# A change to a kernel

A Trainium2 kernel in raw Bass. Each change is traced through the code before it is run; then its result is given, and at the end why.

## The inputs

From the reference program:

~~~python
D_MODEL = 1024
BATCH = 1
SEQ = 256
DEPTH = 2
N_A = DEPTH // 2
N_B = DEPTH - N_A
N_DENSE = (DEPTH + 1) // 2
N_MOE = DEPTH // 2
N_MEM = 256
M_HEADS = 4
M_HEAD_DIM = 64
M_W = M_HEADS * M_HEAD_DIM
A_HEADS = 4
A_QK_DIM = 96
A_V_DIM = 192
A_CHUNK = 64
A_QK_W = A_HEADS * A_QK_DIM
A_V_W = A_HEADS * A_V_DIM
A_IN = 2 * A_QK_W + 2 * A_V_W + 2 * A_HEADS + M_W
MIX_A = A_V_W + M_W
B_HEADS = 6
Q_LORA = 384
KV_LORA = 256
QK_NOPE = 128
QK_ROPE = 64
V_HEAD = 128
B_QK_HEAD = QK_NOPE + QK_ROPE
B_IN = Q_LORA + M_W
MIX_B = B_HEADS * V_HEAD + M_W
ROPE_THETA = 10000.0
Q_BLOCK = 128
D_FF = 3584
N_EXPERTS = 8
TOP_K = 2
EPS = 1e-6
kernel_name = "yoco_mlstm_mla_memory_moe_block"
~~~

The reference program's inputs, by name, type and shape:

~~~text
x: float32 [1, 256, 1024]
mem: float32 [1, 256, 1024]
positions: int32 [1, 256]
a_norm: float32 [1, 1024]
a_w_in: float32 [1, 1024, 2568]
a_gate_bias: float32 [1, 8]
a_head_norm: float32 [1, 768]
a_w_out: float32 [1, 1024, 1024]
b_norm: float32 [1, 1024]
b_w_in: float32 [1, 1024, 640]
b_q_a_norm: float32 [1, 384]
b_w_uq: float32 [1, 384, 1152]
b_q_head_norm: float32 [1, 192]
b_w_out: float32 [1, 1024, 1024]
kv_norm: float32 [1024]
w_dkv: float32 [1024, 320]
kv_a_norm: float32 [256]
w_ukv: float32 [256, 1536]
k_head_norm: float32 [192]
mem_norm: float32 [2, 1024]
mem_w_kv: float32 [2, 1024, 512]
mem_q_norm: float32 [2, 64]
mem_k_norm: float32 [2, 64]
ffn_norm: float32 [2, 1024]
dense_w_gate_up: float32 [1, 1024, 7168]
dense_w_down: float32 [1, 3584, 1024]
moe_router: float32 [1, 1024, 8]
moe_w_gate_up: float32 [1, 8, 1024, 7168]
moe_w_down: float32 [1, 8, 3584, 1024]
~~~

## The kernel

This version passes the check below. Parts that the changes do not touch are left out, as marked.

~~~python
from contextlib import ExitStack
import numpy as np
import concourse.bass as bass
from concourse import mybir
ALU = mybir.AluOpType
ACT = mybir.ActivationFunctionType
AX = mybir.AxisListType
F32 = mybir.dt.float32
FR = mybir.dt.float32r
I32 = mybir.dt.int32
U32 = mybir.dt.uint32
P = 128
EPS = 1e-6
SLOTS = 6
SLOT = 2048
POOL_COLS = 384
CUTS = 3
CAP = 128
NEG = -float(2.0 ** 100)
ROPE_THETA = 10000.0
def build(nc, T, out):
    SEQ, D = T["x"].shape[1:]
    NT = SEQ // P
    KD = D // P
    NMEM = T["mem"].shape[1]
    AH = T["a_gate_bias"].shape[1] // 2
    AV = T["a_head_norm"].shape[1] // AH
    MH, MD = 4, T["mem_q_norm"].shape[1]
    MW = MH * MD
    AIN = T["a_w_in"].shape[2]
    AQ = (AIN - 2 * AH * AV - 2 * AH - MW) // (2 * AH)
    QL = T["b_q_a_norm"].shape[1]
    KVL = T["kv_a_norm"].shape[0]
    QKH = T["b_q_head_norm"].shape[1]
    BH = T["b_w_uq"].shape[2] // QKH
    ROPE = T["w_dkv"].shape[1] - KVL
    NOPE = QKH - ROPE
    VH = T["w_ukv"].shape[1] // BH - NOPE
    FF = T["dense_w_down"].shape[1]
    NE = T["moe_router"].shape[2]
    KF = FF // P
    HR = ROPE // 2
    assert NT == 2 and KD == 8 and NMEM == SEQ and MW == 256 and AH == 4 and BH == 6 and NOPE == P and VH == P
    PASSES = -(-SEQ // CAP)
    x_d, mem_d = T["x"][0], T["mem"][0]
    def rows(w):
        return w.rearrange("(k p) n -> p k n", p=P)
    def cols(w, a, b):
        return rows(w)[:, :, a:b]
# ... lines 50 to 53 left out
    HD = D // 2
# ... lines 55 to 61 left out
    FB = 2 * P
    NB = FF // FB
    PER = 3 * NB
    KH = KD // 2
    W = 2 * FB
    FFN = [("gu", 0, 0), ("gu", 0, 1)]
# ... lines 68 to 71 left out
    def gu_item(b):
        return max(3 * b - 1, 0)
    def dn_item(b):
        return min(3 * b + 4, PER - 1)
    def ffn_parts(gu, dn, n):
        kind, b, h = FFN[n]
        if kind == "gu":
            return [(cols(gu, g * FF + b * FB, g * FF + (b + 1) * FB)[:, h * KH:(h + 1) * KH, :],
                     KH, slice(0, KH), slice(g * FB, (g + 1) * FB)) for g in range(2)]
        return [(rows(dn)[:, 2 * b + kk:2 * b + kk + 1, :], 2, slice(kk, kk + 1), slice(0, D)) for kk in range(2)]
# ... lines 82 to 88 left out
    NS = len(stream)
# ... lines 90 to 102 left out
    BASE_FILLS = fills
    EXPERT_FILLS = 32 * PER // SLOTS
    assert place[FFN0] == 0
    with ExitStack() as ctx:
        def sb(name, shape, dt=F32):
            return ctx.enter_context(nc.sbuf_tensor(name, shape, dt))
        sems = {}
        def S(name):
            if name not in sems:
                sems[name] = ctx.enter_context(nc.semaphore(name))
            return sems[name]
        PS = ctx.enter_context(nc.psum_tensor("PS", [P, 8, 512], F32))
# ... lines 115 to 119 left out
        hhi = sb("hhi", [P, 2, SEQ], FR)
        hlo = sb("hlo", [P, 2, SEQ], FR)
# ... lines 122 to 131 left out
        before = sb("before", [P, P])
        sel = sb("sel", [AH, AH, P])
        NG = 7 * KD + avw // P + QL // P + KVL // P + 4
# ... lines 135 to 153 left out
        def carve(at, *shape):
            n = int(np.prod(shape))
            v = arena[:, at:at + n]
            if len(shape) == 1:
                return v
            names = "abcd"[:len(shape)]
            return v.rearrange(f"p ({' '.join(names)}) -> p {' '.join(names)}",
                               **{c: s for c, s in zip(names, shape)})
# ... lines 162 to 168 left out
        VW = AV + 1
# ... lines 170 to 199 left out
        qTr = xflat[0:ROPE, 0:BH * SEQ].rearrange("p (h s) -> p h s", h=BH)
        vF = mix[:, :, :].rearrange("p a b -> p (a b)")[:, 0:NT * BH * VH].rearrange("p (t h b) -> p t h b", t=NT, b=VH)
        Pb = carve(5760, BH, 384)
        PT = carve(0, BH, 384)
        o = 2 * NT * FB
        Sx = carve(o, NT, CAP); o += NT * CAP
        combe = carve(o, NT); o += NT
        zeros = carve(o, P); o += P
        gate = carve(o, 1); o += 1
        g1row = arena[0:1, o:o + D]; o += D
        xe_ = slice(0, CAP)
        yhi, ylo = xhi[:, :, P:2 * P], xlo[:, :, P:2 * P]
        G = hhi[:, :, P:2 * P]
        NC = (PASSES + 1) * NE
        iota = carve(o, CAP); o += CAP
        iotai = arena[:, o:o + CAP].bitcast(I32); o += CAP
        lg = carve(o, NT, NE); o += NT * NE
        m8 = carve(o, NT, 8); o += NT * 8
        idxf = carve(o, NT, 8); o += NT * 8
        idx8 = arena[:, o:o + NT * 8].bitcast(U32).rearrange("p (a b) -> p a b", a=NT); o += NT * 8
        oh1 = carve(o, NT, NE); o += NT * NE
        oh2 = carve(o, NT, NE); o += NT * NE
        chosen = carve(o, NT, NE); o += NT * NE
        keys = carve(o, NT, NC); o += NT * NC
        combs = carve(o, NT, NC); o += NT * NC
        gt2 = carve(o, 16); o += 16
        assert o <= 9728
        cnt_i = sb("cnt_i", [P, 1], I32)
        NORMS = ["mem", "x0", "mk0", "mk1", "mq0", "hm", "x1", "x2", "ckv", "cq", "mq1", "kh", "qh", "x3"]
        nidx = {n: i for i, n in enumerate(NORMS)}
        def nat(v, W):
            return v.rearrange("p a (h w) -> p a h w", w=W)
        nview = {
            "mem": (memS, memS, D), "x0": (xres[:, :, :], xn[:, :, :], D),
            "mk0": (nat(kS[:, 0], MD), None, MD), "mk1": (nat(kS[:, 1], MD), None, MD),
            "mq0": (nat(mqS, MD), None, MD), "hm": (nat(mix[:, :, 0:avw], AV), None, AV),
            "x1": (xres[:, :, :], xn[:, :, :], D), "x2": (xres[:, :, :], xn[:, :, :], D),
            "ckv": (zS[:, :, 0:KVL], None, KVL), "cq": (cqS, None, QL), "mq1": (nat(mqS1, MD), None, MD),
            "kh": (kF, None, QKH), "qh": (qF, None, QKH), "x3": (xres[:, :, :], xn[:, :, :], D),
        }
        OWN_SUMS = ("mem", "x0", "x1", "x2", "kh", "qh", "x3")
        squares_no, m = {}, 0
        for name in NORMS:
            m += name not in OWN_SUMS
            squares_no[name] = m
        def sums(name):
            return sumsq[:, nidx[name] % 2, :]
        def groups(name):
            v = nview[name][0]
            return int(np.prod(v.shape[1:-1]))
        def shaped(tile, name):
            v = nview[name][0]
            t = tile[:, 0:groups(name)]
            if len(v.shape) == 4:
                t = t.rearrange("p (a b) -> p a b", a=v.shape[1])
            return t
        def sq_of(name):
            v = nview[name][0]
            n = int(np.prod(v.shape[1:]))
            at = {"hm": 2048, "mk0": 9728, "mk1": 9728, "mq0": 9728}.get(name, 9472)
            assert at + n <= arena.shape[1]
            base = arena[:, at:at + n]
            if len(v.shape) == 4:
                return base.rearrange("p (a b c) -> p a b c", a=v.shape[1], b=v.shape[2])
            return base.rearrange("p (a b) -> p a b", a=v.shape[1])
        def bcast(ap, n):
            return bass.AP(ap.tensor, ap.offset, [list(d) for d in ap.ap] + [[0, n]])
# ... lines 267 to 274 left out
        TR = [
            ("mem", memS, 0, [(memT[:, 0], "mem0"), (memT[:, 1], "mem1")]),
            ("x0", xn, 4, [(xT, "a_norm")]),
            ("mix0", mix, 0, [(xT, "head")]),
            ("x1", xn, 0, []),
            ("x2", xn, 0, [(xTk, "kv_norm"), (xT, "b_norm")]),
            ("mix1", mix, 0, [(xT, None)]),
# ... lines 282 to 284 left out
        block = ctx.enter_context(nc.Block())
        UNITS = [(kind, t, g) for kind in ("kv", "q") for t in range(NT) for g in range(BH // 2)]
        UNITS = [(kind, t, g, u % 8) for u, (kind, t, g) in enumerate(UNITS)]
        KQT = [(full[:, 2 * g:2 * g + 2, :], n, 0) for a, b in ((kTn, kTr), (qTn, qTr))
               for full, n in ((a, P), (b, ROPE)) for g in range(BH // 2)]
        KQT = [(dst, n, u % 8) for u, (dst, n, _) in enumerate(KQT)]
        PTB = [6, 7, 0, 1, 2]
        REST = range(2, NB - 2, 2)
        def count(i, per_ffn, r, per_block, const):
            if r is not None:
                const = r * (2 * per_block) + const
            return const if i is None else i * per_ffn + const
        def cuts_before(i):
            return 0 if i is None else PER
        def blocks_before(i):
            return 0 if i is None else NB
        def items_before(i):
            return FFN0 if i is None else NS
        def cut_item(b):
            return [n for n in (3 * b + 1, 3 * b + 2) if n < PER]
        def k_gain(name, g, k):
            if g is None or (g == "head" and k >= avw // P):
                return None
            return gains[:, gcol[g] + k:gcol[g] + k + 1]
        def through(name):
            return item[name] + 1
        @block.sync
        def _(sp):
            def fill_big(h, view):
                k, n = view.shape[1:]
                sp.dma_start(ring[:, h * SLOT:h * SLOT + k * n].rearrange("p (k n) -> p k n", k=k), view).then_inc(S(f"slot_full{h}"), 16)
            def fill_ffn(h, gu, dn, n):
                for view, k, ks, ns in ffn_parts(gu, dn, n):
                    dst = ring[:, h * SLOT:(h + 1) * SLOT].rearrange("p (k n) -> p k n", k=k)
                    sp.dma_start(dst[:, ks, ns], view).then_inc(S(f"slot_full{h}"), 16)
# ... lines 320 to 340 left out
            for n, (name, view) in enumerate(stream):
                if n < 3:
                    continue
                for m in before_it[n]:
                    if stream[m][1] is None:
                        sp.wait_ge(S("lows"), m - FFN0 + 1)
                        sp.wait_ge(S("pool_lows"), m - FFN0 + 1)
# ... lines 348 to 353 left out
            def load_experts(p):
                with sp.Fori(0, NE) as e:
                    gu = T["moe_w_gate_up"][0][bass.ds(e, 1), :, :].rearrange("e d n -> (e d) n")
                    dn = T["moe_w_down"][0][bass.ds(e, 1), :, :].rearrange("e d n -> (e d) n")
                    i = p * NE + e
                    for n in range(PER):
                        sp.wait_ge(S("lows"), i * PER + (PER + n - SLOTS + 1))
                        sp.wait_ge(S("pool_lows"), i * PER + (PER + n - SLOTS + 1))
                        fill_ffn((E0 + n) % SLOTS, gu, dn, n)
            sp.wait_ge(S("through"), NS)
            sp.dma_start(g1row, T["ffn_norm"][1:2]).then_inc(S("g1_in"), 16)
            sp.wait_ge(S("routed"), 1)
            passes = sp.value_load(cnt_i[0:1, 0:1], min_val=1, max_val=PASSES)
            with sp.Fori(0, passes) as p:
                load_experts(p)
            for t in range(NT):
# ... lines 370 to 373 left out
        def _(pool):
# ... lines 375 to 381 left out
            n = [0]
            def rstd_of(name):
                e, g = nidx[name], groups(name)
                if e > 1:
                    pool.wait_ge(S("scaled"), e - 1)
                pool.wait_ge(S("sums"), e + 1)
                pool.tensor_scalar(meansq[:, e % 2, 0:g], sums(name)[:, 0:g], EPS, None, ALU.add).then_inc(S("mean_eps"), 1)
                pool.wait_ge(S("mean_eps"), e + 1)
                pool.tensor_tensor(rstd[:, e % 2, 0:g], meansq[:, e % 2, 0:g], nhalf[:, 0:g], ALU.pow).then_inc(S("rstds"), 1)
            rstd_of("mem")
            rstd_of("x0")
            pool.memset(mask_kq[:, :], 0.0).then_inc(c, 1)
            pool.memset(mask_qk[:, :], 0.0).then_inc(c, 1)
# ... lines 395 to 401 left out
                               pattern=[[1, P]], channel_multiplier=-1).then_inc(c, 1)
            pool.affine_select(out=sel[:, :, :], in_=sel[:, :, :], compare_op=ALU.not_equal, fill=1.0, base=0,
                               pattern=[[-1, AH], [0, P]], channel_multiplier=1).then_inc(c, 1)
            rstd_of("mk0")
            rstd_of("mk1")
            rstd_of("mq0")
            inv = (1.0 / np.float32(ROPE_THETA) ** (np.arange(0, ROPE, 2, dtype=np.float32) / np.float32(ROPE))
                   ).astype(np.float32)
            for j in range(HR):
                last = pool.memset(invf[:, j:j + 1], float(inv[j]))
            last.then_inc(S("freqs"), 1)
            rstd_of("hm")
            rstd_of("x1")
            def lo_of(i, n, r=None):
                pool.wait_ge(S("highs"), count(i, PER, r, 3, cuts_before(i) + n + 1))
                h = ((E0 if i is not None else 0) + n) % SLOTS
                m = SLOT - POOL_COLS
                pool.tensor_tensor(wlo[:, n % CUTS, m:SLOT], ring[:, h * SLOT + m:(h + 1) * SLOT], whi[:, n % CUTS, m:SLOT].bitcast(F32),
                                   ALU.subtract).then_inc(S("pool_lows"), 1)
            def swiglu(i):
                with pool.Fori(0, PER // SLOTS) as r:
                    for n in range(SLOTS):
                        lo_of(i, n, r)
            swiglu(None)
            for name in ("x2", "ckv", "cq", "mq1", "kh", "qh"):
                rstd_of(name)
            rstd_of("x3")
            pool.iota(iotai, pattern=[[1, CAP]], base=0, channel_multiplier=0).then_inc(S("iota_i"), 1)
            pool.wait_ge(S("iota_i"), 1)
            pool.tensor_copy(iota, iotai).then_inc(S("iota"), 1)
            pool.memset(gate, 0.0).then_inc(S("zeros"), 1)
            pool.memset(zeros, 0.0).then_inc(S("zeros"), 1)
            pool.wait_ge(S("routed"), 1)
            passes = pool.value_load(cnt_i[0:1, 0:1], min_val=1, max_val=PASSES)
            with pool.Fori(0, passes) as p:
                with pool.Fori(0, NE) as e:
                    swiglu(p * NE + e)
        @block.scalar
        def _(act):
            def square(name):
                e, (v, dst, w) = nidx[name], nview[name]
                if e > 1:
                    act.wait_ge(S("rstds"), e - 1)
                if name not in OWN_SUMS:
                    if squares_no[name] > 1:
                        act.wait_ge(S("sums"), e)
                    nc.scalar.activation(sq_of(name), v, ACT.Square, scale=float(w) ** -0.5).then_inc(S("squares"), 1)
                    return
                n = groups(name) * w
                junk = {"mem": arena[:, 2048:2048 + n], "kh": whi[:, 0:2, :].rearrange("p a b -> p (a b)")[:, 0:n],
                        "qh": wlo[:, 0:2, :].rearrange("p a b -> p (a b)")[:, 0:n]}.get(name, xflat)
                for g in range(groups(name)):
                    last = nc.scalar.activation(junk[:, g * w:(g + 1) * w], v[:, g], ACT.Square, scale=float(w) ** -0.5, accum_out=sums(name)[:, g:g + 1])
                last.then_inc(S("sums"), 1)
            def y_high():
                nc.scalar.activation(yhi, PS[:, 4:6, :].rearrange("p a (k n) -> p (a k) n", n=P), ACT.Copy,
                                     scale=gate[:, 0:1]).then_inc(S("y_high"), 1)
            def x_high(i):
                act.wait_ge(S("gathered"), i + 1)
                nc.scalar.activation(xhi[:, :, xe_], PS[:, 6:8, :].rearrange("p a (k n) -> p (a k) n", n=CAP),
                                     ACT.Copy).then_inc(S("xhi_ready"), 1)
            def hi_of(i, n, r=None):
                const = items_before(i) + n - CUTS + 1
                if i is not None or n >= CUTS or r is not None:
                    act.wait_ge(S("through"), count(i, PER, r, 3, const))
                h = ((E0 if i is not None else 0) + n) % SLOTS
                base = filled_at[FFN0 + n] if i is None else BASE_FILLS[h] + 32 * (n // SLOTS + 1)
                if r is not None:
                    base = r * 32 + base
                act.wait_ge(S(f"slot_full{h}"), base if i is None else i * EXPERT_FILLS + base)
                nc.scalar.activation(whi[:, n % CUTS, :], ring[:, h * SLOT:(h + 1) * SLOT], ACT.Copy).then_inc(S("highs"), 1)
            def block(i, b, nt, r=None):
                for n in cut_item(b):
                    hi_of(i, n, r)
                if b == 0 and i is not None:
                    act.wait_ge(S("through"), count(i, PER, r, 3, NS))
                    y_high()
                act.wait_ge(S("through"), count(i, PER, r, 3, items_before(i) + gu_item(b) + 2))
                nc.scalar.activation(sil[:, 0:nt], PS[:, 0:nt, 0:FB], ACT.Silu).then_inc(S("silu"), 1)
                if 3 * b + 3 < PER:
                    hi_of(i, 3 * b + 3, r)
                if b == NB - 1 and i is not None:
                    x_high(i + 1)
                act.wait_ge(S("h_turned"), count(i, NB, r, 1, blocks_before(i) + b + 1))
                src = PS[:, 3, :].rearrange("p (a s) -> p a s", a=2)
                nc.scalar.activation(hhi[:, :, 0:nt * P], src[:, :, 0:nt * P], ACT.Copy).then_inc(S("h_high"), 1)
            def swiglu(i, nt):
                hi_of(i, 0)
                for b in (0, 1):
                    block(i, b, nt)
                with act.Fori(0, len(REST)) as r:
                    for b in (2, 3):
                        block(i, b, nt, r)
                for b in (NB - 2, NB - 1):
                    block(i, b, nt)
            def evict(name):
                i, (_, _, bank, dsts) = tidx[name], TR[tidx[name]]
                for b in (0, 2):
                    act.wait_ge(S("transposed"), 4 * i + b + 1)
                    for dst, g in dsts:
                        for k in (2 * b, 2 * b + 1):
                            s = k_gain(name, g, k)
                            last = nc.scalar.activation(dst[:, k, :], PS[:, bank + b, (k % 2) * SEQ:(k % 2 + 1) * SEQ], ACT.Copy,
                                                        scale=1.0 if s is None else s)
                    last.then_inc(S("evicted_even"), 1)
            def mem_softmax(l, bank):
# ... lines 508 to 516 left out
                for b in range(2):
                    act.wait_ge(S("mem_pt"), 4 * l + 2 * b + 1)
                    nc.scalar.activation(mPT[:, b, 0:2].rearrange("p h m q -> p (h m q)"), PS[:, 2 * b, :],
                                         ACT.Copy).then_inc(S("mem_pt_even"), 1)
            act.wait_ge(S("mem_in"), 16)
            square("mem")
# ... lines 523 to 527 left out
            for l in range(2):
                act.wait_ge(S("through"), through(f"memkv{l}"))
                act.wait_ge(S("transposed"), 4)
                nc.scalar.activation(kS[:, l], PS[:, 2 * l:2 * l + 2, 0:MW], ACT.Copy).then_inc(S("kS"), 1)
                nc.scalar.activation(memv[:, l], PS[:, 2 * l:2 * l + 2, MW:2 * MW], ACT.Copy).then_inc(S("memv"), 1)
            act.wait_ge(S("kS"), 2)
            square("mk0")
# ... lines 535 to 538 left out
            nc.scalar.activation(gf, PS[0:AH, 4, SEQ:2 * SEQ], ACT.Identity, bias=bias_f[:, :]).then_inc(S("gate_in"), 1)
            nc.scalar.activation(mqS, PS[:, 5, :].rearrange("p (t n) -> p t n", t=NT), ACT.Copy).then_inc(S("mqS"), 1)
            act.wait_ge(S("gate_abs"), 1)
            nc.scalar.activation(gt, gt, ACT.Exp, scale=-1.0).then_inc(S("gate_exp"), 1)
# ... lines 543 to 547 left out
            for b in range(2):
                last = nc.scalar.activation(qT[0:AQ, 2 * b:2 * b + 2, :], PS[0:AQ, 6 + b, :].rearrange("p (h s) -> p h s", h=2), ACT.Copy)
            last.then_inc(S("qT"), 1)
            for half in range(2):
# ... lines 552 to 555 left out
            act.wait_ge(S("gate_m"), 1)
            nc.scalar.activation(gem, gm, ACT.Exp, scale=-1.0).then_inc(S("gate_em"), 1)
            act.wait_ge(S("gN"), 1)
            for h in range(AH):
                act.wait_ge(S("decay_arg"), h + 1)
                for s0, c0, c1 in ((0, 0, SEQ), (1, SEQ, SEQ + P)):
                    last = nc.scalar.activation(Dm[:, h, c0:c1], PS[:, h, c0:c1], ACT.Exp, bias=gN[:, 0, s0, h:h + 1])
                last.then_inc(S("decay"), 1)
            mem_softmax(0, 4)
            act.wait_ge(S("h_out"), 1)
            square("hm")
            evict("mix0")
            act.wait_ge(S("x_sum"), 1)
            square("x1")
            for k in range(KD):
                if k % 2 == 0:
                    act.wait_ge(S("transposed"), 4 * tidx["x1"] + k // 2 + 1)
                last = nc.scalar.activation(xhi[:, k, :], PS[:, k // 2, (k % 2) * SEQ:(k % 2 + 1) * SEQ], ACT.Copy,
                                            scale=k_gain("x1", "ffn0", k))
                if k % 2 == 1:
                    last.then_inc(S("x1_high"), 1)
            swiglu(None, NT)
            act.wait_ge(S("x_sum"), 2)
            square("x2")
            act.wait_ge(S("angles"), 1)
# ... lines 581 to 583 left out
            act.wait_ge(S("through"), through("dkv"))
            nc.scalar.activation(zS, PS[:, 4:6, 0:KVL + ROPE], ACT.Copy).then_inc(S("zS"), 1)
            act.wait_ge(S("through"), through("cq"))
            nc.scalar.activation(cqS, PS[:, 6:8, 0:QL], ACT.Copy).then_inc(S("cqS"), 1)
            act.wait_ge(S("through"), through("mq"))
            nc.scalar.activation(mqS1, PS[:, 0, :].rearrange("p (t n) -> p t n", t=NT), ACT.Copy).then_inc(S("mqS"), 1)
            act.wait_ge(S("zS"), 1)
            square("ckv")
# ... lines 592 to 595 left out
            for u, (kind, t, g, bank) in enumerate(UNITS):
                if u % 6 == 5:
                    act.wait_ge(S("through"), through("ukv" if u == 5 else "uq"))
                else:
                    act.wait_ge(S("unit"), u + 1 - u // 6)
                if kind == "kv":
                    src = PS[:, bank, :].rearrange("p (h a n) -> p h a n", h=2, a=2)
                    kdst = kF.rearrange("p (t h) n -> p t h n", t=NT)[:, t, 2 * g:2 * g + 2, 0:NOPE]
                    nc.scalar.activation(kdst, src[:, :, 0], ACT.Copy)
                    last = nc.scalar.activation(vF[:, t, 2 * g:2 * g + 2], src[:, :, 1], ACT.Copy)
                else:
                    dst = qF.rearrange("p (t h) n -> p t h n", t=NT)[:, t, 2 * g:2 * g + 2]
                    last = nc.scalar.activation(dst, PS[:, bank, 0:2 * QKH].rearrange("p (h n) -> p h n", h=2), ACT.Copy)
                last.then_inc(S("unit_out"), 1)
                if u == 5:
# ... lines 611 to 615 left out
            for u, (dst, rws, bank) in enumerate(KQT):
                if u % 2 == 0:
                    act.wait_ge(S("kq_t"), u + 1)
                    nc.scalar.activation(dst, PS[0:rws, bank, :].rearrange("p (h s) -> p h s", h=2), ACT.Copy).then_inc(S("kq_even"), 1)
            act.wait_ge(S("att_max"), 1)
            for h in range(BH):
# ... lines 622 to 625 left out
            for u, bank in enumerate(PTB):
                if u % 2 == 0:
                    act.wait_ge(S("att_pt"), u + 1)
                    n = min(512, BH * 384 - 512 * u)
                    nc.scalar.activation(PT.rearrange("p a b -> p (a b)")[:, 512 * u:512 * u + n], PS[:, bank, 0:n],
                                         ACT.Copy).then_inc(S("att_pt_even"), 1)
            mem_softmax(1, 4)
            evict("mix1")
# ... lines 634 to 641 left out
            with act.Fori(0, passes) as p:
                with act.Fori(0, NE) as e:
                    swiglu(p * NE + e, 1)
            act.wait_ge(S("through"), passes * (NE * PER) + NS)
            y_high()
        @block.tensor
        def _(pe):
            mm = nc.tensor.matmul
            def tr(dst, src):
                return nc.tensor.transpose(dst, src, ident[0:src.shape[0], 0:src.shape[0]])
            def slot(name, *shape):
                n = item[name]
                pe.wait_ge(S(f"slot_full{place[n]}"), filled_at[n])
                at = place[n] * SLOT
                return ring[:, at:at + int(np.prod(shape))].rearrange("p (k n) -> p k n", k=shape[0])
            def transposes(name):
                _, src, bank, _ = TR[tidx[name]]
                for b in range(4):
                    for k in (2 * b, 2 * b + 1):
                        for t in range(NT):
                            last = tr(PS[:, bank + b, (k % 2) * SEQ + t * P:(k % 2) * SEQ + (t + 1) * P], src[:, t, k * P:(k + 1) * P])
                    last.then_inc(S("transposed"), 1)
            def evicted(name):
                n = 2 * sum(1 for t in TR[:tidx[name] + 1] if t[3])
                pe.wait_ge(S("evicted_even"), n)
                pe.wait_ge(S("evicted_odd"), n)
            def natural(banks, src, w, n, nk=KD, c0=0):
                for t in range(NT):
                    bank, at = banks[t]
                    for k in range(nk):
                        last = mm(PS[:, bank, at:at + n], lhsT=src[:, k, t * P:(t + 1) * P], rhs=w[:, k, c0:c0 + n],
                                  start=(k == 0), stop=(k == nk - 1))
                return last
            def mem_attention(l, kT_, qT_, q_sem, q_val):
                pe.wait_ge(S(q_sem), q_val)
                pe.wait_ge(S("memkT"), 2)
                for par in range(2):
                    for t in range(NT):
                        for pair in range(2):
                            last = mm(PS[:, 4 + 2 * t + par, pair * 256:(pair + 1) * 256],
                                      lhsT=qT_[par * MD:(par + 1) * MD, pair, t * P:(t + 1) * P],
                                      rhs=kT_[par * MD:(par + 1) * MD, pair, :], start=True, stop=True)
                last.then_inc(S("mem_scores"), 1)
# ... lines 685 to 700 left out
            def project_out(names):
                for hh, name in enumerate(names):
                    w = slot(name, KD, HD)
                    natural([(4 + hh, 0), (6 + hh, 0)], xT, w, HD).then_inc(S("through"), 1)
            pe.wait_ge(S("ident"), 1)
            pe.wait_ge(S("scaled"), nidx["mem"] + 1)
# ... lines 707 to 719 left out
            for half in range(2):
                for k in range(KD):
                    mm(PS[0:AH, 4, half * SEQ:(half + 1) * SEQ], lhsT=w[:, k, half * AH:(half + 1) * AH], rhs=xT[:, k, :],
                       start=(k == 0), stop=(k == KD - 1))
            natural([(5, 0), (5, MW)], xT, w, MW, c0=2 * AH).then_inc(S("through"), 1)
            for name, bank in (("q", 6), ("k", 0)):
                if name == "k":
# ... lines 727 to 790 left out
            project_out(("aout0", "aout1"))
            pe.wait_ge(S("scaled"), nidx["x1"] + 1)
            transposes("x1")
            def three(out_, xh, xl, wh, wl, first, last):
                mm(out_, lhsT=xh, rhs=wh, start=first, stop=False)
                mm(out_, lhsT=xh, rhs=wl, start=False, stop=False)
                return mm(out_, lhsT=xl, rhs=wh, start=False, stop=last)
            def cut_weights(i, n, r=None):
                pe.wait_ge(S("pool_lows"), count(i, PER, r, 3, cuts_before(i) + n + 1))
                pe.wait_ge(S("lows"), count(i, PER, r, 3, cuts_before(i) + n + 1))
                return n % CUTS
            def gate_up(i, b, nt, r=None):
                for h in range(2):
                    j = cut_weights(i, gu_item(b) + h, r)
                    for k in range(KH):
                        if i is None and b == 0 and k % 2 == 0:
                            pe.wait_ge(S("x1_low"), (h * KH + k) // 2 + 1)
                        for t in range(nt):
                            x_ = slice(t * P, (t + 1) * P)
                            last = three(PS[:, t, :], xhi[:, h * KH + k, x_], xlo[:, h * KH + k, x_], whi[:, j, k * W:(k + 1) * W],
                                         wlo[:, j, k * W:(k + 1) * W], h == 0 and k == 0, h == 1 and k == KH - 1)
                    last.then_inc(S("through"), 1)
            def down(i, b, nt, r=None):
                j = cut_weights(i, dn_item(b), r)
                pe.wait_ge(S("h_low"), count(i, NB, r, 1, blocks_before(i) + b + 1))
                for kk in range(2):
                    for t in range(nt):
                        for hh in range(2):
                            x_, c0 = slice(t * P, (t + 1) * P), kk * D + hh * HD
                            last = three(PS[:, 4 + 2 * t + hh, :], hhi[:, kk, x_], hlo[:, kk, x_], whi[:, j, c0:c0 + HD],
                                         wlo[:, j, c0:c0 + HD], b == 0 and kk == 0, b == NB - 1 and kk == 1)
                last.then_inc(S("through"), 1)
            def turn_hidden(i, b, nt, r=None):
                pe.wait_ge(S("h_ready"), count(i, NB, r, 1, blocks_before(i) + b + 1))
                for kk in range(2):
                    for t in range(nt):
                        last = tr(PS[:, 3, kk * SEQ + t * P:kk * SEQ + (t + 1) * P], hn[:, t, kk * P:(kk + 1) * P])
                last.then_inc(S("h_turned"), 1)
            def swiglu(i, nt, after_first=None, after_second=None, after_last=None):
                gate_up(i, 0, nt)
                if after_first:
                    after_first()
                turn_hidden(i, 0, nt)
                gate_up(i, 1, nt)
                down(i, 0, nt)
                turn_hidden(i, 1, nt)
                if after_second:
                    after_second()
                with pe.Fori(0, len(REST)) as r:
                    for b in (2, 3):
                        gate_up(i, b, nt, r)
                        down(i, b - 1, nt, r)
                        turn_hidden(i, b, nt, r)
                for b in (NB - 2, NB - 1):
                    gate_up(i, b, nt)
                    if b == NB - 1 and after_last:
                        after_last()
                    down(i, b - 1, nt)
                    turn_hidden(i, b, nt)
                down(i, NB - 1, nt)
            swiglu(None, NT)
            pe.wait_ge(S("scaled"), nidx["x2"] + 1)
            transposes("x2")
            evicted("x2")
            w = slot("dkv", KD, KVL + ROPE)
            natural([(4, 0), (5, 0)], xTk, w, KVL + ROPE).then_inc(S("through"), 1)
            w = slot("cq", KD, QL)
            natural([(6, 0), (7, 0)], xT, w, QL).then_inc(S("through"), 1)
            w = slot("mq", KD, MW)
            natural([(0, 0), (0, MW)], xT, w, MW).then_inc(S("through"), 1)
# ... lines 861 to 876 left out
            for u, (kind, t, g, bank) in enumerate(UNITS):
# ... lines 878 to 881 left out
                if u >= 8:
                    pe.wait_ge(S("unit_out"), u - 8 + 1)
                src, nk, n = (ckvT, 2, 2 * (NOPE + VH)) if kind == "kv" else (cqT, 3, 2 * QKH)
                for k in range(nk):
                    last = mm(PS[:, bank, 0:n], lhsT=src[:, k, t * P:(t + 1) * P], rhs=w[:, k, g * n:(g + 1) * n],
                              start=(k == 0), stop=(k == nk - 1))
                last.then_inc(S("through") if u % 6 == 5 else S("unit"), 1)
            for u, (dst, rws, bank) in enumerate(KQT):
                who, part = ("k", u) if u < 6 else ("q", u - 6)
                if part == 0:
                    pe.wait_ge(S("roped"), 1 if who == "k" else 2)
                if u == 0:
                    pe.wait_ge(S("unit_out"), 12)
                if u >= 8:
                    pe.wait_ge(S("kq_even" if u % 2 == 0 else "kq_odd"), (u - 8) // 2 + 1)
                src = (kF if who == "k" else qF).rearrange("p (t h) n -> p t h n", t=NT)
                for h in (2 * (part % 3), 2 * (part % 3) + 1):
# ... lines 899 to 911 left out
            for u, bank in enumerate(PTB):
                for f in range(4 * u, min(4 * u + 4, 3 * BH)):
                    h, b = f // 3, f % 3
                    if b == 0 or f == 4 * u:
                        pe.wait_ge(S("att_exp"), BH if u >= 2 else h + 1)
                    last = tr(PS[:, bank, (f % 4) * P:(f % 4 + 1) * P], Pb[:, h, b * P:(b + 1) * P])
                last.then_inc(S("att_pt"), 1)
# ... lines 919 to 945 left out
            def gather(last_sem="gathered"):
                for k in range(KD):
                    for t in range(NT):
                        last = mm(PS[:, 6 + k // 4, (k % 4) * CAP:(k % 4 + 1) * CAP], lhsT=xn[:, t, k * P:(k + 1) * P],
                                  rhs=Sx[:, t, :], start=(t == 0), stop=(t == NT - 1))
                last.then_inc(S("gathered"), 1)
            def combine(i):
                pe.wait_ge(S("y_low"), i + 1)
                pe.wait_ge(S("G_ready"), i + 1)
                for t in range(NT):
                    for hh in range(2):
                        for part in (yhi, ylo):
                            last = mm(PS[:, (6, 1)[t] + hh, :].rearrange("p (k n) -> p k n", n=P), lhsT=G[:, t, :],
                                      rhs=part[:, hh * KH:(hh + 1) * KH, :], start=part is yhi, stop=part is ylo)
                    last.then_inc(S("combined"), 1)
# ... lines 961 to 976 left out
                    def next_tokens():
                        pe.wait_ge(S("dispatch"), i + 2)
                        pe.wait_ge(S("added"), i * NT + NT)
                        gather()
                    def turn_gates():
                        pe.wait_ge(S("added"), i * NT + NT)
                        for t in range(NT):
                            tr(PS[:, 2, t * P:(t + 1) * P], Sx[:, t, :])
                        for t in range(NT):
                            last = mm(PS[:, 2, SEQ:SEQ + 1], lhsT=Sx[:, t, :], rhs=combe[:, t:t + 1], start=(t == 0), stop=(t == NT - 1))
                        last.then_inc(S("G_turned"), 1)
# ... lines 988 to 992 left out
        def _(dve):
            v = nc.vector
            chain = [0]
            def then(ins):
                chain[0] += 1
                ins.then_inc(S("dve_step"), 1)
                dve.wait_ge(S("dve_step"), chain[0])
            def norm(name, gain=None):
                e, (src, dst, w), g = nidx[name], nview[name], groups(name)
                dst = src if dst is None else dst
                if name not in OWN_SUMS:
                    dve.wait_ge(S("squares"), squares_no[name])
                    v.tensor_reduce(shaped(sums(name), name), sq_of(name), AX.X, ALU.add).then_inc(S("sums"), 1)
                dve.wait_ge(S("rstds"), e + 1)
                if gain is not None:
                    for k in range(g):
                        last = v.scalar_tensor_tensor(out=dst[:, k], in0=src[:, k], scalar=rstd[:, e % 2, k:k + 1], in1=gain,
                                                      op0=ALU.mult, op1=ALU.mult)
                elif w == D:
                    for t in range(NT):
                        last = v.tensor_scalar(dst[:, t], src[:, t], rstd[:, e % 2, t:t + 1], None, ALU.mult)
                else:
                    last = v.tensor_tensor(dst, src, bcast(shaped(rstd[:, e % 2, :], name), w), ALU.mult)
                last.then_inc(S("scaled"), 1)
            def evict(name):
                i, (_, _, bank, dsts) = tidx[name], TR[tidx[name]]
                for b in (1, 3):
                    dve.wait_ge(S("transposed"), 4 * i + b + 1)
                    for dst, g in dsts:
                        for k in (2 * b, 2 * b + 1):
                            s, src = k_gain(name, g, k), PS[:, bank + b, (k % 2) * SEQ:(k % 2 + 1) * SEQ]
                            if s is None:
                                last = v.tensor_copy(dst[:, k, :], src)
                            else:
                                last = v.tensor_scalar(dst[:, k, :], src, s, None, ALU.mult)
                    last.then_inc(S("evicted_odd"), 1)
            def lo_of(i, n, r=None):
                dve.wait_ge(S("highs"), count(i, PER, r, 3, cuts_before(i) + n + 1))
                h = ((E0 if i is not None else 0) + n) % SLOTS
                m = SLOT - POOL_COLS
                v.tensor_tensor(wlo[:, n % CUTS, 0:m], ring[:, h * SLOT:h * SLOT + m], whi[:, n % CUTS, 0:m].bitcast(F32),
                                ALU.subtract).then_inc(S("lows"), 1)
            def block(i, b, nt, r=None):
                for n in cut_item(b):
                    lo_of(i, n, r)
                if b == 0 and i is not None:
                    y_low(i)
                dve.wait_ge(S("silu"), count(i, NB, r, 1, blocks_before(i) + b + 1))
                v.tensor_tensor(hn[:, 0:nt], PS[:, 0:nt, FB:2 * FB], sil[:, 0:nt], ALU.mult).then_inc(S("h_ready"), 1)
                if 3 * b + 3 < PER:
                    lo_of(i, 3 * b + 3, r)
                if b == 0 and i is not None:
                    add(i, "added")
                if b == NB - 1 and i is not None:
                    gathered(i + 1)
                dve.wait_ge(S("h_high"), count(i, NB, r, 1, blocks_before(i) + b + 1))
                src = PS[:, 3, :].rearrange("p (a s) -> p a s", a=2)
                v.tensor_tensor(hlo[:, :, 0:nt * P], src[:, :, 0:nt * P], hhi[:, :, 0:nt * P].bitcast(F32),
                                ALU.subtract).then_inc(S("h_low"), 1)
            def y_low(i):
                dve.wait_ge(S("y_high"), i + 1)
                v.scalar_tensor_tensor(out=ylo, in0=PS[:, 4:6, :].rearrange("p a (k n) -> p (a k) n", n=P), scalar=gate[:, 0:1],
                                       in1=yhi.bitcast(F32), op0=ALU.mult, op1=ALU.subtract).then_inc(S("y_low"), 1)
            def next_dispatch(i):
                dve.wait_ge(S("G_turned"), i + 1)
                v.tensor_copy(G, PS[:, 2, 0:SEQ].rearrange("p (t s) -> p t s", t=NT)).then_inc(S("G_ready"), 1)
                v.tensor_copy(gate, PS[:, 2, SEQ:SEQ + 1])
                for t in range(NT):
                    last = v.tensor_scalar(Sx[:, t], iota, keys[:, t, bass.ds(i + 1, 1)], None, ALU.is_equal)
                v.tensor_copy(combe, combs[:, :, bass.ds(i + 1, 1)].rearrange("p t a -> p (t a)")).then_inc(S("dispatch"), 1)
            def swiglu(i, nt):
                lo_of(i, 0)
                for b in (0, 1):
                    block(i, b, nt)
                if i is not None:
                    next_dispatch(i)
                with dve.Fori(0, len(REST)) as r:
                    for b in (2, 3):
                        block(i, b, nt, r)
                for b in (NB - 2, NB - 1):
                    block(i, b, nt)
            def mem_max(l, bank):
                dve.wait_ge(S("mem_scores"), l + 1)
                for t in range(NT):
                    src = PS[:, bank + 2 * t:bank + 2 * t + 2, :].rearrange("p par (pair m) -> p pair par m", pair=2)
                    last = v.tensor_reduce(smax[:, t * MH:(t + 1) * MH].rearrange("p (a b) -> p a b", a=2), src, AX.X, ALU.max)
                then(last)
                v.tensor_scalar(sbias[:, 0:8], smax[:, 0:8], -float(MD) ** -0.5, None, ALU.mult).then_inc(S("mem_max"), 1)
            def mem_turned(l):
                for b in range(2):
                    dve.wait_ge(S("mem_pt"), 4 * l + 2 * b + 2)
                    v.tensor_copy(mPT[:, b, 2:4].rearrange("p h m q -> p (h m q)"), PS[:, 2 * b + 1, :]).then_inc(S("mem_pt_odd"), 1)
            def mem_out(l):
                dve.wait_ge(S("mem_exp"), l + 1)
                then(v.reciprocal(srec[:, 0:8], ssum[:, 0:8]))
                dve.wait_ge(S("mem_out"), l + 1)
                v.tensor_tensor(nat(mix[:, :, D - MW:D], MD), PS[:, 4, :].rearrange("p (t h n) -> p t h n", t=NT, h=MH),
                                bcast(srec[:, 0:8].rearrange("p (a b) -> p a b", a=NT), MD), ALU.mult).then_inc(S("mixed"), 1)
            def add_out(n):
                dve.wait_ge(S("through"), n)
                last = v.tensor_tensor(xres[:, :, :].rearrange("p t (a b) -> p (t a) b", a=2), PS[:, 4:8, :],
                                       xres[:, :, :].rearrange("p t (a b) -> p (t a) b", a=2), ALU.add)
                last.then_inc(S("x_sum"), 1)
# ... lines 1096 to 1106 left out
            dve.wait_ge(S("gate_in"), 2)
            v.scalar_tensor_tensor(out=gt, in0=gf, scalar=-1.0, in1=gf, op0=ALU.mult, op1=ALU.max).then_inc(S("gate_abs"), 1)
            v.memset(gone, 1.0)
            then(v.tensor_scalar(gf, gf, 0.0, None, ALU.min))
# ... lines 1111 to 1149 left out
            then(v.tensor_copy(dv, src[:, :, :, AV]))
            then(v.scalar_tensor_tensor(out=dv, in0=dv, scalar=-1.0, in1=dv, op0=ALU.mult, op1=ALU.max))
            then(v.tensor_tensor(dv, dv, gN[:, 1], ALU.max))
            then(v.reciprocal(den[:, :], den[:, :]))
            hview = nat(mix[:, :, 0:avw], AV)
            for t in range(NT):
                last = v.tensor_tensor(hview[:, t], src[:, t, :, 0:AV], bcast(dv[:, t], AV), ALU.mult)
            last.then_inc(S("h_out"), 1)
            mem_max(0, 4)
            mem_turned(0)
            norm("hm")
            dve.wait_ge(S("scaled"), nidx["hm"] + 1)
            dve.wait_ge(S("og"), 2)
            v.tensor_tensor(mix[:, :, 0:avw], mix[:, :, 0:avw], og, ALU.mult)
            mem_out(0)
            evict("mix0")
            add_out(through("aout1"))
            dve.wait_ge(S("x_sum"), 1)
            norm("x1")
            for k in range(KD):
                if k % 2 == 0:
                    dve.wait_ge(S("x1_high"), k // 2 + 1)
                last = v.scalar_tensor_tensor(out=xlo[:, k, :], in0=PS[:, k // 2, (k % 2) * SEQ:(k % 2 + 1) * SEQ],
                                              scalar=k_gain("x1", "ffn0", k), in1=xhi[:, k, :].bitcast(F32),
                                              op0=ALU.mult, op1=ALU.subtract)
                if k % 2 == 1:
                    last.then_inc(S("x1_low"), 1)
            TWO_PI = 2.0 * np.pi
            part, left = [], TWO_PI
# ... lines 1179 to 1183 left out
            HALF_TURN = 3.1415925
# ... lines 1185 to 1192 left out
            for c in part:
                then(v.scalar_tensor_tensor(out=rot[:, 0], in0=rot[:, 1], scalar=-c, in1=rot[:, 0], op0=ALU.mult, op1=ALU.add))
            v.tensor_scalar(rot[:, 2], rot[:, 0], HALF_TURN, -HALF_TURN, ALU.min, ALU.max)
            then(v.tensor_scalar(rot[:, 3], rot[:, 0], float(np.pi / 2), None, ALU.add))
            then(v.tensor_scalar(rot[:, 1], rot[:, 3], float(np.pi), -TWO_PI, ALU.is_gt, ALU.mult))
            then(v.tensor_tensor(rot[:, 3], rot[:, 3], rot[:, 1], ALU.add))
            v.tensor_scalar(rot[:, 3], rot[:, 3], HALF_TURN, -HALF_TURN, ALU.min, ALU.max).then_inc(S("angles"), 1)
            swiglu(None, NT)
            add_out(FFN0 + PER)
            dve.wait_ge(S("x_sum"), 2)
            norm("x2")
# ... lines 1204 to 1207 left out
            def per_head(ap, n):
                dims = [list(d) for d in ap.ap]
                return bass.AP(ap.tensor, ap.offset, dims[:-1] + [[0, n]] + dims[-1:])
# ... lines 1211 to 1310 left out
            for t in range(NT):
                last = v.tensor_copy(G[:, t, :], zeros)
            last.then_inc(S("G_ready"), 1)
            dve.wait_ge(S("g1_rows"), 1)
            dve.wait_ge(S("x3_read"), 1)
# ... lines 1316 to 1321 left out
            def gathered(i):
                dve.wait_ge(S("xhi_ready"), i + 1)
                v.tensor_tensor(xlo[:, :, xe_], PS[:, 6:8, :].rearrange("p a (k n) -> p (a k) n", n=CAP),
                                xhi[:, :, xe_].bitcast(F32), ALU.subtract).then_inc(S("xlo_ready"), 1)
            def add(i, sem):
                for t in range(NT):
                    dve.wait_ge(S("combined"), i * NT + (t + 1))
                    xv = xres[:, t].rearrange("p (a b) -> p a b", a=2)
                    v.tensor_tensor(xv, PS[:, (6, 1)[t]:(6, 1)[t] + 2, :], xv, ALU.add).then_inc(S(sem), 1)
# ... lines 1331 to 1337 left out
_NAMES = ["x", "mem", "positions", "a_norm", "a_w_in", "a_gate_bias", "a_head_norm", "a_w_out", "b_norm", "b_w_in",
# ... lines 1339 to 1341 left out
def kernel(**inputs):
# ... lines 1343 to 1346 left out
    for name in _NAMES:
        a = np.ascontiguousarray(inputs[name])
        arrays[f"in_{name}"] = a
        views[name] = nc.dram_tensor(f"in_{name}", a.shape, mybir.dt.from_np(a.dtype), kind="ExternalInput").ap()
    shape = arrays["in_x"].shape
    out = nc.dram_tensor("out_x", shape, F32, kind="ExternalOutput").ap()
# ... lines 1353 to 1356 left out
~~~

## The check

Each version is built for the chip and then run in the instruction-level simulator with its race detector on. The run must end, and the outputs must be finite and agree with the reference within bounds. A version can fail by a data race, a semaphore race, a deadlock, NaN or inf, wrong values, a read of memory that it has not written, or a refusal by the build. The simulator fills memory that was never written with NaN and refuses most reads of bytes that still belong to an earlier tile.

## Change 1, to the kernel above

~~~diff
--- before.py
+++ after.py
@@ -209,7 +209,6 @@
         g1row = arena[0:1, o:o + D]; o += D
         xe_ = slice(0, CAP)
         yhi, ylo = xhi[:, :, P:2 * P], xlo[:, :, P:2 * P]
-        G = hhi[:, :, P:2 * P]
         NC = (PASSES + 1) * NE
         iota = carve(o, CAP); o += CAP
         iotai = arena[:, o:o + CAP].bitcast(I32); o += CAP
@@ -225,6 +224,7 @@
         gt2 = carve(o, 16); o += 16
         assert o <= 9728
         cnt_i = sb("cnt_i", [P, 1], I32)
+        G = sb("G", [P, NT, P], FR)
         NORMS = ["mem", "x0", "mk0", "mk1", "mq0", "hm", "x1", "x2", "ckv", "cq", "mq1", "kh", "qh", "x3"]
         nidx = {n: i for i, n in enumerate(NORMS)}
         def nat(v, W):
@@ -294,6 +294,8 @@
             if r is not None:
                 const = r * (2 * per_block) + const
             return const if i is None else i * per_ffn + const
+        def hcols(b, nt):
+            return slice(0, SEQ) if nt == NT else slice(b % 2 * P, b % 2 * P + P)
         def cuts_before(i):
             return 0 if i is None else PER
         def blocks_before(i):
@@ -411,17 +413,24 @@
                 last = pool.memset(invf[:, j:j + 1], float(inv[j]))
             last.then_inc(S("freqs"), 1)
             rstd_of("hm")
-            rstd_of("x1")
             def lo_of(i, n, r=None):
                 pool.wait_ge(S("highs"), count(i, PER, r, 3, cuts_before(i) + n + 1))
                 h = ((E0 if i is not None else 0) + n) % SLOTS
                 m = SLOT - POOL_COLS
                 pool.tensor_tensor(wlo[:, n % CUTS, m:SLOT], ring[:, h * SLOT + m:(h + 1) * SLOT], whi[:, n % CUTS, m:SLOT].bitcast(F32),
                                    ALU.subtract).then_inc(S("pool_lows"), 1)
+            for n in range(CUTS):
+                lo_of(None, n)
+            rstd_of("x1")
             def swiglu(i):
-                with pool.Fori(0, PER // SLOTS) as r:
-                    for n in range(SLOTS):
+                if i is not None:
+                    for n in range(CUTS):
+                        lo_of(i, n)
+                with pool.Fori(0, PER // SLOTS - 1) as r:
+                    for n in range(CUTS, CUTS + SLOTS):
                         lo_of(i, n, r)
+                for n in range(PER - CUTS, PER):
+                    lo_of(i, n)
             swiglu(None)
             for name in ("x2", "ckv", "cq", "mq1", "kh", "qh"):
                 rstd_of(name)
@@ -472,7 +481,8 @@
                 nc.scalar.activation(whi[:, n % CUTS, :], ring[:, h * SLOT:(h + 1) * SLOT], ACT.Copy).then_inc(S("highs"), 1)
             def block(i, b, nt, r=None):
                 for n in cut_item(b):
-                    hi_of(i, n, r)
+                    if i is not None or b > 0:
+                        hi_of(i, n, r)
                 if b == 0 and i is not None:
                     act.wait_ge(S("through"), count(i, PER, r, 3, NS))
                     y_high()
@@ -484,9 +494,10 @@
                     x_high(i + 1)
                 act.wait_ge(S("h_turned"), count(i, NB, r, 1, blocks_before(i) + b + 1))
                 src = PS[:, 3, :].rearrange("p (a s) -> p a s", a=2)
-                nc.scalar.activation(hhi[:, :, 0:nt * P], src[:, :, 0:nt * P], ACT.Copy).then_inc(S("h_high"), 1)
+                nc.scalar.activation(hhi[:, :, hcols(b, nt)], src[:, :, 0:nt * P], ACT.Copy).then_inc(S("h_high"), 1)
             def swiglu(i, nt):
-                hi_of(i, 0)
+                if i is not None:
+                    hi_of(i, 0)
                 for b in (0, 1):
                     block(i, b, nt)
                 with act.Fori(0, len(REST)) as r:
@@ -565,6 +576,8 @@
             act.wait_ge(S("h_out"), 1)
             square("hm")
             evict("mix0")
+            for n in range(CUTS):
+                hi_of(None, n)
             act.wait_ge(S("x_sum"), 1)
             square("x1")
             for k in range(KD):
@@ -816,7 +829,8 @@
                 for kk in range(2):
                     for t in range(nt):
                         for hh in range(2):
-                            x_, c0 = slice(t * P, (t + 1) * P), kk * D + hh * HD
+                            c0, h0 = kk * D + hh * HD, hcols(b, nt).start + t * P
+                            x_ = slice(h0, h0 + P)
                             last = three(PS[:, 4 + 2 * t + hh, :], hhi[:, kk, x_], hlo[:, kk, x_], whi[:, j, c0:c0 + HD],
                                          wlo[:, j, c0:c0 + HD], b == 0 and kk == 0, b == NB - 1 and kk == 1)
                 last.then_inc(S("through"), 1)
@@ -845,6 +859,9 @@
                     gate_up(i, b, nt)
                     if b == NB - 1 and after_last:
                         after_last()
+                        turn_hidden(i, b, nt)
+                        down(i, b - 1, nt)
+                        continue
                     down(i, b - 1, nt)
                     turn_hidden(i, b, nt)
                 down(i, NB - 1, nt)
@@ -1034,7 +1051,8 @@
                                 ALU.subtract).then_inc(S("lows"), 1)
             def block(i, b, nt, r=None):
                 for n in cut_item(b):
-                    lo_of(i, n, r)
+                    if i is not None or b > 0:
+                        lo_of(i, n, r)
                 if b == 0 and i is not None:
                     y_low(i)
                 dve.wait_ge(S("silu"), count(i, NB, r, 1, blocks_before(i) + b + 1))
@@ -1047,7 +1065,7 @@
                     gathered(i + 1)
                 dve.wait_ge(S("h_high"), count(i, NB, r, 1, blocks_before(i) + b + 1))
                 src = PS[:, 3, :].rearrange("p (a s) -> p a s", a=2)
-                v.tensor_tensor(hlo[:, :, 0:nt * P], src[:, :, 0:nt * P], hhi[:, :, 0:nt * P].bitcast(F32),
+                v.tensor_tensor(hlo[:, :, hcols(b, nt)], src[:, :, 0:nt * P], hhi[:, :, hcols(b, nt)].bitcast(F32),
                                 ALU.subtract).then_inc(S("h_low"), 1)
             def y_low(i):
                 dve.wait_ge(S("y_high"), i + 1)
@@ -1055,13 +1073,14 @@
                                        in1=yhi.bitcast(F32), op0=ALU.mult, op1=ALU.subtract).then_inc(S("y_low"), 1)
             def next_dispatch(i):
                 dve.wait_ge(S("G_turned"), i + 1)
-                v.tensor_copy(G, PS[:, 2, 0:SEQ].rearrange("p (t s) -> p t s", t=NT)).then_inc(S("G_ready"), 1)
+                v.tensor_copy(G[:, :, :], PS[:, 2, 0:SEQ].rearrange("p (t s) -> p t s", t=NT)).then_inc(S("G_ready"), 1)
                 v.tensor_copy(gate, PS[:, 2, SEQ:SEQ + 1])
                 for t in range(NT):
                     last = v.tensor_scalar(Sx[:, t], iota, keys[:, t, bass.ds(i + 1, 1)], None, ALU.is_equal)
                 v.tensor_copy(combe, combs[:, :, bass.ds(i + 1, 1)].rearrange("p t a -> p (t a)")).then_inc(S("dispatch"), 1)
             def swiglu(i, nt):
-                lo_of(i, 0)
+                if i is not None:
+                    lo_of(i, 0)
                 for b in (0, 1):
                     block(i, b, nt)
                 if i is not None:
@@ -1163,6 +1182,8 @@
             v.tensor_tensor(mix[:, :, 0:avw], mix[:, :, 0:avw], og, ALU.mult)
             mem_out(0)
             evict("mix0")
+            for n in range(CUTS):
+                lo_of(None, n)
             add_out(through("aout1"))
             dve.wait_ge(S("x_sum"), 1)
             norm("x1")
~~~

### Trace

1. The hunks, in order.
- `G` stops being `hhi[:, :, P:2 * P]` and becomes `sb("G", [P, NT, P], FR)`: 2·128·4 = 1024 bytes per partition.
- `hcols(b, nt)` is new: columns 0:256 for nt = 2; for nt = 1, 0:128 when b is even and 128:256 when b is odd.
- Pool: `lo_of(None, 0..2)` moves ahead of `rstd_of("x1")`; `swiglu` is split into head, `Fori` and tail. Touches `highs`, `pool_lows`, `wlo`.
- ACT: `hi_of(None, 0..2)` moves to after `evict("mix0")`; `h_high` writes `hhi[:, :, hcols(b, nt)]`.
- PE: `down` reads hidden columns from `hcols`; with `after_last`, `turn_hidden(13)` goes ahead of `down(12)`. Touches bank 3 and `h_turned`.
- DVE: `lo_of(None, 0..2)` moves to after `evict("mix0")`; `hlo` uses `hcols`; `G` is written as `G[:, :, :]`.

2. Constants: FF = 3584, FB = 256, NB = 14, PER = 42, SLOTS = 6, CUTS = 3. `REST` = range(2, 12, 2), so five trips, covering blocks 2 to 11. Blocks 12 and 13 are the tail. Items of block 13 are gate/up 38 and 39; `dn_item(12)` = 40 and `dn_item(13)` = 41.

3. Is the new `G` legal and written before it is read? The first writer printed is `v.tensor_copy(G[:, t, :], zeros)` for t = 0, 1, then `G_ready`. `combine(i)` waits `G_ready` at i + 1. The later write covers `G[:, :, :]`, shape [128, 2, 128], from `PS[:, 2, 0:SEQ]` rearranged to the same shape. DVE writes SBUF and PE reads it as `lhsT`: legal. `next_dispatch` rewrites it after `G_turned`, which PE issues as before. The other allocations are partly left out, so no space total can be formed; growth is 1 KiB.

4. Does the Pool split cover each item once? Counts are `r * 6 + n + 1`. Head: 0, 1, 2. The loop has 42 // 6 − 1 = 6 trips: r = 0 gives 3..8, r = 3 gives 21..26, r = 5 gives 33..38. Tail: 39, 40, 41. That makes 42. `n % CUTS` and the ring slot are unaffected by 6r, and n up to 8 is reduced by `% SLOTS`. For `i = None` the head is the early loop; for an expert it is inside `swiglu`. Closed.

5. Do ACT and DVE also cut items 0..2 of the dense block exactly once? `swiglu` guards `hi_of(i, 0)` and `lo_of(i, 0)` by `i is not None`; `cut_item(0)` = [1, 2] is guarded by `i is not None or b > 0`. The early loops supply 0, 1, 2. Next comes item 3 in block 0, with `hi_of` waiting `through` ≥ FFN0 + 1, so item 0 is consumed before whi slot 0 is rewritten. Order is 0, 1, 2, 3 on all three engines. Closed.

6. Can the early cut deadlock? ACT waits `slot_full` for FFN0..FFN0+2. `place[FFN0] == 0` puts them in ring slots 0, 1, 2. An `aout` weight is 8·512 = 4096 elements, two slots; if the two sit just before slot 0 they hold 2–3 and 4–5, so item 2 needs `aout0` finished. The stream construction is left out. On PE, `project_out(("aout0", "aout1"))` depends on the mix0 evictions, and both `evict("mix0")` calls precede the early loops. PE needs no `highs`, `lows` or `rstds` of x1 for it. So PE reaches `through`, SP fills, ACT cuts, Pool and DVE subtract, and only then do `add_out`, `square("x1")` and `rstd_of("x1")` run. Pool's wait is on `highs`, which ACT raises before `square("x1")`. No cycle.

7. Might `whi` or `wlo` still be in use at the earlier point? Without a `through` wait, `hi_of(None, 0)` writes `whi` where earlier it followed `x1_high`. Any views laid there in the first layer are left out. ACT has passed the `transposed` waits of mix0, whose source `mix` is the product of head outputs, `og` and memory attention. Scratch behind those results has been read by then. What remains in the printed code is `mix`, `xT`, `xres` and the ring: x1 squares go to `xflat`, x1 cuts to `xhi` and `xlo`. The `kh`/`qh` use of `whi` and `wlo` as junk is in the second layer. DVE and Pool write disjoint columns of `wlo` (0:1664 and 1664:2048) after `highs`. Closed on the printed lines.

8. May the earlier `lows` let SP overwrite a slot too soon? SP refills slot 0 with item 6 after both `lows` and `pool_lows` reach 1, meaning both subtractions of item 0 finished, and `highs` came before both. ACT waited on `slot_full0` before those. No wait is overtaken.

9. Alternating halves in an expert. `down(i, b)` reads start b % 2 · 128; ACT and DVE write that half for the same b. `down(1)` at loop b = 2 reads half 1; `down(2)` at b = 3 reads half 0; `down(13)` reads half 1. Bank 3 is read as `src[:, :, 0:128]`, matching `turn_hidden` at t = 0. For nt = 2 the start is 0 and `h0 = t * P`, as before. Half 1 formerly held G; G has left.

10. The reorder at b = 13: PE runs `gate_up(13)`, the gather, `turn_hidden(13)`, `down(12)`, `down(13)`. Is `hhi` half 1 free when ACT writes block 13? Its last reader is `down(11)`, issued in iteration 12. ACT waits `h_turned` for block 13, raised by a later PE matmul; the Trainium skill states that matmuls start and complete in program order. `down(12)` meanwhile reads half 0. Closed. Block 0 of the next expert rewrites half 0 only after its own `turn_hidden`, later than `down(12)`.

11. Does `turn_hidden(13)` overwrite bank 3 while block 12 is still being read? The old order had `down(12)` wait for `h_low` first; that wait is now later. What remains is `pe.wait_ge(S("h_ready"), ...)` for block 13. On DVE the block-12 subtraction from bank 3 precedes `lo_of(40)`, `lo_of(41)` and the block-13 multiply that raises `h_ready`. The Trainium skill gives VectorE a strict FIFO queue, and an older read followed by three instructions on that pipe is finished when the last completes; the DRAIN description agrees. ACT's read of bank 3 is before DVE's, through `h_high`. So the write follows both reads.

12. Does the reorder make a cycle? `h_ready(13)` needs `silu(13)` and cuts 40 and 41. `hi_of(40)` needs items through 37, `hi_of(41)` through 38, and the silu needs 38 and 39; all are `gate_up(13)` or earlier. None needs `down(12)`. ACT's `x_high` waits the gather, which PE issues before `turn_hidden(13)`. DVE raises `h_ready` before `gathered(i + 1)`. `down(12)` then finds `h_low` 13; `down(13)` needs `h_low` 14, fed by `h_turned` 14, already issued. `through` still counts 40 then 41. `continue` in the last trip leaves the final `down(13)` to run. Accumulation in banks 4 and 5 is untouched by a transpose in bank 3.

13. Forecast: every count, half and ordering examined closes. The riskiest new access is the bank 3 transpose of block 13 before `down(12)`, closed by its `h_ready` wait with DVE order. Remaining doubt: the unseen SBUF total with 1 KiB added and unseen views over `whi`/`wlo`. A pass is expected.

Verdict before the run: it passes the check (chance of passing: 86 in 100).

### Result

The version failed with a data race.

~~~text
PsumBankConflict: PSUM bank conflict (core 0): PE WRITE(PS) and the earlier DVE READ(PS) both use PSUM bank 1, partitions 0-31, and nothing orders them: the earlier instruction is DVE instruction #78 and engine PE is only synchronized with DVE instructions through #76.
Prior Instruction I-3770 : DVE TensorScalarPtr out=[dt.float32r@xlo_set+768:[[2048, 128], [1, 256]]] in=[dt.float32@PS_set+768:[[4096, 128], [1, 256]], dt.float32@gains_set+43:[[71, 128], [1, 1]], dt.float32@xhi_set+768:[[2048, 128], [1, 256]]] op0=AluOpType.mult reverse0=False op1=AluOpType.subtract reverse1=False apply_transpose=False is_tensor_scalar_addr=False is_scalar_tensor_tensor=True is_tensor_tensor_scan=False negate_second_output=False  update:S[x1_low]++1
Current Instruction I-2221 :  PE Matmult out=[dt.float32@PS_set+512:[[4096, 128], [1, 512]]] in=[dt.float32r@whi_set:[[6144, 128], [1, 512]], dt.float32r@xhi_set+128:[[2048, 128], [1, 128]]] start_tensor_calc=True stop_tensor_calc=False tile_size=(128, 128) tile_position=(0, 0) 
~~~

## Trying a fix

The message has PE writing bank 1 while DVE instruction #78 may still read it. That read is the x1 cut of k = 3 (`PS` offset 768); `x1_low` reaches 1 at k = 1, #76, and 2 at #78. The PE line is `gate_up(None, 0, 2)` with h = k = 0, t = 1, output offset 512. Its wait is `x1_low` >= 1, which frees bank 0 only. Formerly its `lows` >= 1 came from `lo_of(None, 0)`, after all eight cuts on DVE; the hunk that moves this loop ahead of `add_out` removed that order. The repair can order both output banks' cuts before the first matmul: `x1_low` >= `nt` = 2. Waiting on PE keeps the early cuts. Banks 2 and 3 need nothing here: `turn_hidden(None, 0)` waits for `h_ready`, later on DVE than every cut.

~~~diff
--- before.py
+++ after.py
@@ -818,5 +818,5 @@
                     for k in range(KH):
                         if i is None and b == 0 and k % 2 == 0:
-                            pe.wait_ge(S("x1_low"), (h * KH + k) // 2 + 1)
+                            pe.wait_ge(S("x1_low"), max(nt, (h * KH + k) // 2 + 1))
                         for t in range(nt):
                             x_ = slice(t * P, (t + 1) * P)
~~~

At k = 0 the wait becomes 2, which follows #78 on DVE; ACT's reads of banks 0 and 1 precede it through `x1_high`. Later waits stay 2, 3 and 4. DVE's x1 cuts wait for no matmul of `gate_up`, so no cycle arises, and no space is added. The remaining risk is a second fault behind this one, in the alternating `hhi` halves or the early bank 3 transpose; both orders close on the printed lines. Chance of passing: 88 in 100.

The patched version passed the check.

The run confirms that the wait for 2 orders both banks' cuts before block 0's first matmul; the patched version was not run on a chip. The patch cures the fault and keeps the early cuts. It gives up one small overlap: the t = 0 matmuls of k = 0 write bank 0 only and could start at `x1_low` 1, with the wait for 2 placed before t = 1.

## Why change 1 failed

The rule is in the code and the message: a matmul's write and another engine's access to the same PSUM bank and quadrant must be ordered one way or the other, whichever columns they touch, and a read of values that the matmul overwrites must come first. Here the matmul writes all 512 columns of bank 1, so both reads of that bank must come first. In the passing kernel `cut_weights(None, 0)` hid the short `x1_low` wait, since its `lows` came after the whole `x1_low` loop on DVE.

A chip would be exposed: the Trainium skill's PSUM page says a TensorE write and a VectorE read meeting in one bank and quadrant raise an error and can spoil the read; a read that came after the matmul's write would have found its sums in place of the `x1` values. Not run on a chip.

The trace in hindsight. Steps 6 and 7 are true for what they ask but leave PSUM out, and step 8 ends on a false sentence. Step 6 noted that the cuts now precede `square("x1")`, but asked only about deadlock. Step 7 listed "`mix`, `xT`, `xres` and the ring" and left out PSUM. Step 8's "No wait is overtaken" looked only at SP, while `cut_weights` on PE also waits on `lows` and relied on its old place.

Step 11's conclusion held: the message does not fault bank 3, and the patched version keeps that order and passes. Step 13's choice of riskiest access was wrong: the race was in block 0 of the dense layer.

To carry over. When an instruction that raises a semaphore moves earlier on its engine, list every waiter and the older accesses on that engine which the wait used to cover, PSUM banks included, then check that each access which conflicts with what the waiter does next is still ordered before it.
